# A change to a kernel

A Trainium2 kernel in Tile. Each change is traced through the code before it is run; then its result is given, and at the end why.

## The inputs

From the reference program:

~~~python
D_MODEL = 1024
BATCH = 1
SEQ = 256
DEPTH = 2
N_A_LAYERS = DEPTH // 2
N_B_LAYERS = DEPTH - N_A_LAYERS
HEAD_DIM = 64
SB_HEADS = D_MODEL // HEAD_DIM
SWA_Q_HEADS = D_MODEL // HEAD_DIM
SWA_KV_HEADS = 4
SWA_GROUP = SWA_Q_HEADS // SWA_KV_HEADS
WINDOW = 128
Q_BLOCK = 128
D_FF = 2816
ROPE_THETA = 10000.0
RMS_EPS = 1e-6
FFN_RES_SCALE = 0.5
kernel_name = "yoco_stickbreak_swa_sink_macaron"
_drawn_inputs = setup_inputs
def setup_inputs(seed: int = 0) -> dict:
    key = jax.random.key(seed)
    ks = jax.random.split(key, 20)
    f32 = jnp.float32
    def w(k, shape, fan_in):
        return jax.random.normal(k, shape, f32) * (fan_in ** -0.5)
    def gain(k, shape):
        return 1.0 + 0.02 * jax.random.normal(k, shape, f32)
    return {
        "x": jax.random.normal(ks[0], (BATCH, SEQ, D_MODEL), f32),
        "ffn1_norm": gain(ks[1], (DEPTH, D_MODEL)),
        "ffn1_w_in": w(ks[2], (DEPTH, D_MODEL, 2 * D_FF), D_MODEL),
        "ffn1_w_out": w(ks[3], (DEPTH, D_FF, D_MODEL), D_FF),
        "mix_norm": gain(ks[4], (DEPTH, D_MODEL)),
        "ffn2_norm": gain(ks[5], (DEPTH, D_MODEL)),
        "ffn2_w_in": w(ks[6], (DEPTH, D_MODEL, 2 * D_FF), D_MODEL),
        "ffn2_w_out": w(ks[7], (DEPTH, D_FF, D_MODEL), D_FF),
        "sb_w_qkv": w(ks[8], (N_A_LAYERS, D_MODEL, 3 * SB_HEADS * HEAD_DIM), D_MODEL),
        "sb_w_o": w(ks[9], (N_A_LAYERS, SB_HEADS * HEAD_DIM, D_MODEL), SB_HEADS * HEAD_DIM),
        "kv_norm": gain(ks[10], (D_MODEL,)),
        "kv_w": w(ks[11], (D_MODEL, 2 * SWA_KV_HEADS * HEAD_DIM), D_MODEL),
        "swa_w_q": w(ks[12], (N_B_LAYERS, D_MODEL, SWA_Q_HEADS * HEAD_DIM), D_MODEL),
        "swa_sinks": 0.5 * jax.random.normal(ks[13], (N_B_LAYERS, SWA_Q_HEADS), f32),
        "swa_w_o": w(ks[14], (N_B_LAYERS, SWA_Q_HEADS * HEAD_DIM, D_MODEL), SWA_Q_HEADS * HEAD_DIM),
        "final_norm": gain(ks[15], (D_MODEL,)),
    }
def setup_inputs(seed=0):
    import zlib
    import numpy as np
    out = dict(_drawn_inputs(seed))
    spreads = {}
    factors = {'ffn1_norm': 4.679,
     'mix_norm': 4.036,
     'ffn2_norm': 5.643,
     'kv_norm': 8.0,
     'swa_sinks': 31.089,
     'final_norm': 8.177}
    for name, (base, spread) in spreads.items():
        noise = np.random.default_rng([zlib.crc32(name.encode()), seed]).standard_normal(out[name].shape)
        drawn = base * np.exp(spread * noise) if base else spread * noise
        out[name] = __import__('jax').numpy.asarray(drawn.astype(out[name].dtype))
    for name, factor in factors.items():
        out[name] = (out[name] * factor).astype(out[name].dtype)
    return out
~~~

## The kernel

This version passes the check below.

~~~python
from contextlib import ExitStack
import concourse.bass as bass
import concourse.tile as tile
from concourse import bass_utils, mybir
from concourse.masks import make_identity
from concourse._compat import with_exitstack
F32 = mybir.dt.float32
F32R = mybir.dt.float32r
BF16 = mybir.dt.bfloat16
AF = mybir.ActivationFunctionType
ALU = mybir.AluOpType
AX = mybir.AxisListType
P = 128
D = 1024
KD = D // P
NT = 2
S = NT * P
DFF = 2816
KF = DFF // P
HD = 64
H = 16
KVH = 4
EPS = 1e-6
NEG = -1.0e30
Y_A = (3600, 3900, 3100)
Y_FREE = 900
Y_KV = 700
Y_UA = 4100
Y_UB = (4500, 4500)
Y_QK = 1000
G_TP = 3
Y_QT = (4000, 1200)
Y_KT = 3500
Y_O = 3700
Y_INTO = 2000
Y_B = (1700, 2300, 2200, 1500)
Y_ST = (3500, 1500, 700)
Y_SG = (700, 600)
Y_SQ0 = 300
Y_SQ = 1700
Y_POW = 500
Y_NAT = (3000, 2500)
PAIRS = 5
RAWS = 3
PIECE = 512
EVERY = 1000
SOLO = 0
TAIL = 4
ORDER_O = [((0, 1, 2, 3), (0, 1, 2, 3, 4, 5)), ((4, 5, 6, 7), (0, 1, 2, 3, 4, 5))]
ORDER_OB = [((0, 1, 2, 3), (0, 1, 2, 3, 4, 5)), ((4, 5, 6, 7), (0, 1, 2, 3, 4, 5))]
V1_AT = 3
HOLD = 0
TAIL_N = 8
N_KV = 1
ORDER_FFN = [(t, [k]) for k in range(KF - TAIL_N) for t in range(NT)] + [(t, list(range(KF - TAIL_N, KF))) for t in range(NT)]
@with_exitstack
def kernel_body(
    ctx: ExitStack,
    tc: tile.TileContext,
    x, ffn1_norm, ffn1_w_in, ffn1_w_out, mix_norm, ffn2_norm, ffn2_w_in, ffn2_w_out,
    sb_w_qkv, sb_w_o, kv_norm, kv_w, swa_w_q, swa_sinks, swa_w_o, final_norm,
    rope, out,
):
    nc = tc.nc
    PE, ACT, DVE, POOL = nc.tensor, nc.scalar, nc.vector, nc.gpsimd
    def sb(name, bufs, **kw):
        return ctx.enter_context(tc.tile_pool(name=name, bufs=bufs, **kw))
    ctx.enter_context(tc.manual_schedule(engines={getattr(mybir.EngineType, e) for e in ("PE", "Activation", "DVE", "Pool")}))
    const = sb("const", 1)
    hpool = sb("hpool", 1)
    npool = sb("npool", 2)
    xtp = sb("xtp", 1)
    rawp = sb("rawp", RAWS)
    pairp = sb("pairp", PAIRS)
    kvp = sb("kvp", 1)
    psum = sb("psum", 3, space=bass.MemoryType.PSUM)
    def bank(name):
        return psum.tile([P, 512], F32, name=name, tag="bank", bufs=6)
    def tp(name):
        return psum.tile([P, 512], F32, name=name, tag="tp", bufs=2)
    class Weave:
        def __init__(self):
            self.time, self.chains, self.inside, self.critical = 0.0, [], False, 0
        def spend(self, ns):
            self.time += ns
            if not self.inside:
                for c in list(self.chains):
                    while c in self.chains and c[0] <= self.time:
                        self.step(c)
                stream.pump()
        def step(self, c):
            was, self.inside = self.inside, True
            try:
                c[0] = self.time + next(c[1])
            except StopIteration:
                self.chains.remove(c)
            self.inside = was
        def start(self, gen):
            c = [self.time, gen]
            self.chains.append(c)
            self.step(c)
            return c
        def wait_for(self, cond):
            while not cond():
                c = min(self.chains, key=lambda c: c[0])
                self.time = max(self.time, c[0])
                self.step(c)
                if not self.inside:
                    stream.pump()
        def wait(self, *cs):
            self.wait_for(lambda: not any(c in self.chains for c in cs))
        def until(self, *cs):
            while any(c in self.chains for c in cs):
                yield 200
    class Stream:
        def __init__(self):
            self.plan, self.tiles = [], []
            self.loads, self.taken, self.free = 0, 0, [0.0] * PAIRS
            self.work, self.next, self.hold = None, 0.0, False
        def add(self, src, a, b, uses):
            self.plan.append((src, a, b, uses))
        def load(self, most=1000):
            while self.loads < most and self.loads < len(self.plan) and self.loads < len(self.tiles) + RAWS - (self.work is not None):
                src, a, b, uses = self.plan[self.loads]
                raw = None
                if src is not None:
                    raw = rawp.tile([P, a, b], F32, name="raw", tag="raw")
                    if self.loads == 1:
                        for i in range(0, a, 2):
                            nc.sync.dma_start(out=raw[:, i:i + 2], in_=src[:, i:i + 2])
                    elif self.loads:
                        nc.sync.dma_start(out=raw, in_=src)
                self.plan[self.loads] = (raw, a, b, uses)
                self.loads += 1
        def split(self, n):
            raw, a, b, uses = self.plan[n]
            hi = pairp.tile([P, a, b], F32R, name="w_hi", tag="hi")
            lo = pairp.tile([P, a, b], F32R, name="w_lo", tag="lo")
            self.tiles.append([hi, lo, uses])
            if raw is None:
                return
            r, h_, l_ = [w.rearrange("p a b -> p (a b)") for w in (raw, hi, lo)]
            prev = None
            if n == 0:
                for i in range(0, a * b, PIECE):
                    now = slice(i, i + PIECE)
                    ACT.copy(out=h_[:, now], in_=r[:, now])
                    POOL.tensor_sub(out=l_[:, now], in0=r[:, now], in1=h_[:, now].bitcast(F32))
                    yield
                return
            for i in range(0, a * b + PIECE, PIECE):
                if prev:
                    eng = POOL if i == PIECE and n >= SOLO and not weave.critical else DVE
                    eng.tensor_sub(out=l_[:, prev], in0=r[:, prev], in1=h_[:, prev].bitcast(F32))
                if i < a * b:
                    prev = slice(i, i + PIECE)
                    ACT.copy(out=h_[:, prev], in_=r[:, prev])
                    yield
        def piece(self, now=True):
            if self.work is None:
                if not self.free or len(self.tiles) == len(self.plan) or (not now and self.free[0] > weave.time):
                    return False
                self.free.pop(0)
                self.load()
                self.work = self.split(len(self.tiles))
            try:
                next(self.work)
            except StopIteration:
                self.work = None
                self.load()
            return True
        def pump(self):
            while not self.hold and self.next <= weave.time and self.piece(False):
                self.next = max(self.next, weave.time - 1500) + EVERY
            self.next = max(self.next, weave.time - 1500)
        def take(self):
            n = self.taken
            self.taken += 1
            while len(self.tiles) <= n or (len(self.tiles) == n + 1 and self.work is not None):
                assert self.piece(), "no room for the next weight tile"
            return self.tiles[n]
        def used(self, tile_):
            tile_[2] -= 1
            if tile_[2] == 0:
                self.free.append(weave.time + Y_FREE)
    weave, stream = Weave(), Stream()
    busy = [0]
    def room(n):
        return busy[0] + n <= 6
    def grab(n):
        while not room(n):
            yield 200
        busy[0] += n
    def mm(ps, lhsT, rhs, start, stop):
        PE.matmul(ps, lhsT=lhsT, rhs=rhs, start=start, stop=stop, skip_group_check=True)
    def cols(n, passes=1):
        weave.spend(passes * max(n, 256) / 2.4)
    hT = hpool.tile([P, KD, S], F32, name="hT")
    hN = hpool.tile([P, NT, D], F32, name="hN")
    grow = const.tile([64, P], F32, name="grow")
    gcol = const.tile([P, 64], F32, name="gcol")
    norms = [(ffn1_norm, 16), (mix_norm, 16), (ffn2_norm, 16), (kv_norm, 8)]
    def gain_rows(i):
        vec, n = norms[i]
        src = vec.rearrange("l (m p) -> (l m) p", p=P) if n == 16 else vec.rearrange("(m p) -> m p", p=P)
        nc.sync.dma_start(out=grow[16 * i:16 * i + n, :], in_=src)
    def gain(i, layer=0):
        return gcol[:, 16 * i + 8 * layer:16 * i + 8 * layer + 8]
    xs = x[0].rearrange("(t p) d -> p t d", p=P)
    def load_x(c):
        nc.sync.dma_start(out=hN[:, :, 256 * c:256 * c + 256], in_=xs[:, :, 256 * c:256 * c + 256])
    gain_rows(0)
    load_x(0)
    ident = const.tile([P, P], F32, name="ident")
    make_identity(nc, ident)
    identb = const.tile([P, P], BF16, name="identb")
    POOL.tensor_copy(out=identb, in_=ident)
    mhalf = const.tile([P, 1], F32, name="mhalf")
    POOL.memset(mhalf, -0.5)
    def triangle(name, base, sign, value, dt):
        f = const.tile([P, P], F32, name=name + "_f", tag="tri_f", bufs=2)
        POOL.memset(f, 0.0)
        POOL.affine_select(out=f, in_=f, compare_op=ALU.is_ge, fill=value, base=base,
                           pattern=[[-sign, P]], channel_multiplier=sign)
        m = const.tile([P, P], dt, name=name)
        POOL.tensor_copy(out=m, in_=f)
        return m
    mask_sb = triangle("mask_sb", -1, -1, NEG, BF16)
    mask_win = const.tile([P, S], F32, name="mask_win")
    POOL.memset(mask_win, 0.0)
    for i, (base, sign) in enumerate(((-1, -1), (0, 1))):
        POOL.affine_select(out=mask_win[:, i * P:(i + 1) * P], in_=mask_win[:, i * P:(i + 1) * P],
                           compare_op=ALU.is_ge, fill=NEG, base=base, pattern=[[-sign, P]],
                           channel_multiplier=sign)
    ntri = triangle("ntri", -1, -1, -1.0, F32R)
    onesf = const.tile([P, P], F32, name="onesf", tag="tri_f", bufs=2)
    POOL.memset(onesf, -1.0)
    ones = const.tile([P, P], F32, name="ones")
    POOL.memset(ones, 1.0)
    nones = const.tile([P, P], F32R, name="nones")
    POOL.tensor_copy(out=nones, in_=onesf)
    def half(j):
        return slice(j * 512, (j + 1) * 512)
    class Norm:
        def __init__(self, xT_, g):
            self.xh, self.xl = xT_
            self.g, self.made = g, [None] * KD
            self.acc = npool.tile([P, 2, S], F32, name="sq_acc", tag="sq_acc", bufs=1)
            self.rb = npool.tile([P, S], F32, name="rb", tag="rb")
            self.root = None
        def square(self, k):
            sq = self.acc if k == 0 else npool.tile([P, 2, S], F32, name="sq", tag="sq")
            ACT.activation(out=sq, in_=hT[:, k:k + 2], func=AF.Square, scale=1.0 / 32.0)
            if k:
                (DVE if k == KD - 2 else POOL).tensor_add(out=self.acc, in0=self.acc, in1=sq)
            if k == KD - 2:
                self.root = weave.start(self.roots())
        def roots(self):
            yield Y_ST[0]
            ps = bank("mean")
            for t in range(NT):
                for i in range(2):
                    mm(ps[:, t:t + 1], self.acc[:, i, t * P:(t + 1) * P], ones[:, 0:1], t + i == 0, i == 1)
            base = npool.tile([P, NT], F32, name="base", tag="base")
            DVE.tensor_scalar(out=base, in0=ps[:, 0:NT], scalar1=EPS, scalar2=None, op0=ALU.add)
            self.rs = npool.tile([P, NT], F32, name="rs", tag="rs")
            POOL.tensor_tensor(out=self.rs, in0=base, in1=mhalf.to_broadcast([P, NT]), op=ALU.pow)
            weave.critical = 0
            yield Y_ST[1]
            diag = npool.tile([P, S], F32, name="diag", tag="diag", bufs=1)
            for t in range(NT):
                ts_ = slice(t * P, (t + 1) * P)
                DVE.tensor_scalar(out=diag[:, ts_], in0=ident, scalar1=self.rs[:, t:t + 1], scalar2=None, op0=ALU.mult)
            yield Y_ST[2]
            ps = bank("root")
            for t in range(NT):
                ts_ = slice(t * P, (t + 1) * P)
                mm(ps[:, ts_], ones, diag[:, ts_], t == 0, t == 1)
            cols(S, 4)
            DVE.tensor_copy(out=self.rb, in_=ps[:, 0:S])
    def scaled_parts(xh, xl, g, k):
        ACT.mul(out=xh[:, k], in_=hT[:, k], mul=g[:, k:k + 1])
        DVE.scalar_tensor_tensor(out=xl[:, k], in0=hT[:, k], scalar=g[:, k:k + 1], in1=xh[:, k].bitcast(F32),
                                 op0=ALU.mult, op1=ALU.subtract)
    def split_to(hi, lo, src):
        ACT.copy(out=hi, in_=src)
        DVE.tensor_sub(out=lo, in0=src, in1=hi.bitcast(F32))
    def transposes(ps, srcs):
        for i, src in enumerate(srcs):
            PE.transpose(out=ps[:, i * P:(i + 1) * P], in_=src, identity=ident)
            cols(P)
    def quarters(ps):
        return ps.rearrange("p (a b) -> p a b", a=4)
    def mm3(ps, w, k, sl, xh, xl, first, last, stand):
        for i, (wp, xp) in enumerate(((w[0], xh), (w[1], xh), (w[0], xl))):
            pair = (wp[:, k, sl], xp) if stand else (xp, wp[:, k, sl])
            mm(ps, *pair, first and i == 0, last and i == 2)
        stream.used(w)
        cols(ps.shape[-1], 3)
    def new_xT(pool, name):
        return (pool.tile([P, KD, S], F32R, name=name + "_h", bufs=1),
                pool.tile([P, KD, S], F32R, name=name + "_l", bufs=1))
    def by_k(w):
        return w.rearrange("(k p) n -> p k n", p=P)
    every = slice(None)
    def dense512(ps, t, xT_, made, w):
        xh, xl = xT_
        ts_ = slice(t * P, (t + 1) * P)
        for k in range(KD):
            weave.wait(made[k])
            mm3(ps, w[k // 4], k % 4, every, xh[:, k, ts_], xl[:, k, ts_], k == 0, k == KD - 1, False)
    def dense_T(ps, pair, fs, norm, by_k=False):
        jk = [(j, k) for j in range(2) for k in range(KD)]
        for j, k in sorted(jk, key=lambda x: x[1]) if by_k else jk:
            weave.wait(norm.made[k])
            mm3(ps[:, j * S:(j + 1) * S], pair[j], k, fs, norm.xh[:, k], norm.xl[:, k],
                j == 0 and k == 0, k == KD - 1, True)
    def plan512(wv, c):
        for i in range(2):
            stream.add(wv[:, 4 * i:4 * i + 4, c:c + 512], 4, 512, 8)
    def plan256(wv, c):
        stream.add(wv[:, :, c:c + 256], KD, 256, 16)
    def plan_out(w, uses=16):
        wv = by_k(w)
        for k in range(0, wv.shape[1], 2):
            stream.add(wv[:, k:k + 2, :], 2, D, uses)
    def plan_ffn(w_in, w_out, then=None, uses=16):
        wv = by_k(w_in)
        for n, c in enumerate(range(0, DFF, 256)):
            if n == N_KV and then:
                then()
            plan256(wv, c)
            plan256(wv, DFF + c)
        plan_out(w_out, uses)
    def plan_all():
        plan_ffn(ffn1_w_in[0], ffn1_w_out[0])
        wv = by_k(sb_w_qkv[0])
        plan512(wv, 2 * D)
        for g in range(4):
            if g == V1_AT:
                plan512(wv, 2 * D + 512)
            plan256(wv, 256 * g)
            plan256(wv, D + 256 * g)
        if V1_AT == 4:
            plan512(wv, 2 * D + 512)
        plan_out(sb_w_o[0])
        plan_ffn(ffn2_w_in[0], ffn2_w_out[0])
        stream.add(None, KD, S, 2 * KD)
        plan_ffn(ffn1_w_in[1], ffn1_w_out[1], lambda: plan512(by_k(kv_w), 0))
        plan512(by_k(swa_w_q[0]), 0)
        plan512(by_k(swa_w_q[0]), 512)
        plan_out(swa_w_o[0])
        plan_ffn(ffn2_w_in[1], ffn2_w_out[1], uses=8)
    def out_proj(ah, al, nk, scale, norm, order, ready):
        acc, wt = {}, {}
        def mms(k, m):
            if k not in wt:
                wt[k] = wt[k + 1] = stream.take()
            weave.wait(*ready(k))
            if m // 2 not in acc:
                weave.wait_for(lambda: room(1))
                busy[0] += 1
                acc[m // 2] = bank(f"acc{m // 2}")
            mm3(acc[m // 2][:, m % 2 * S:(m % 2 + 1) * S], wt[k], k % 2, slice(m * P, (m + 1) * P),
                ah[:, k], al[:, k], k == 0 and m % 2 == 0, k == nk - 1, True)
        def finish(i):
            ms = slice(2 * i, 2 * i + 2)
            DVE.scalar_tensor_tensor(out=hT[:, ms], in0=two(acc[i]), scalar=scale, in1=hT[:, ms],
                                     op0=ALU.mult, op1=ALU.add)
            busy[0] -= 1
            weave.critical = 1
            for m in (2 * i, 2 * i + 1):
                scaled_parts(norm.xh, norm.xl, norm.g, m)
            norm.square(2 * i)
            return
            yield
        for ms, ks in order:
            for k in ks:
                for m in ms:
                    mms(k, m)
        stream.next += HOLD
        for i in range(KD // 2):
            for k in range(ks[-1] + 1, nk):
                for m in (2 * i, 2 * i + 1):
                    mms(k, m)
            norm.made[2 * i] = norm.made[2 * i + 1] = weave.start(finish(i))
        return norm
    def out_last(ah, al, scale, g):
        acc, done = [None, None], [[], []]
        wt = {}
        hg = [hT.rearrange("p k s -> p (k s)")[:, t * D:(t + 1) * D] for t in range(NT)]
        def mms(t, k, halves=(0, 1)):
            if k not in wt:
                wt[k] = wt[k + 1] = stream.take()
            if acc[t] is None:
                acc[t] = [bank(f"acc{t}{j}") for j in range(2)]
            ts_ = slice(t * P, (t + 1) * P)
            for j in halves:
                mm3(acc[t][j], wt[k], k % 2, half(j), ah[:, k, ts_], al[:, k, ts_], k == 0, k == KF - 1, False)
        def finish(t):
            ssq = npool.tile([P, 2], F32, name="ssq", tag="ssq")
            for j in range(2):
                while j not in done[t]:
                    yield 50
                hs = hN[:, t, half(j)]
                DVE.scalar_tensor_tensor(out=hs, in0=acc[t][j], scalar=scale, in1=hs, op0=ALU.mult, op1=ALU.add)
                sq = npool.tile([P, 512], BF16, name="sq_n", tag="sq")
                ACT.activation(out=sq, in_=hs, func=AF.Square, scale=1.0 / 32.0, accum_out=ssq[:, j:j + 1])
                DVE.tensor_mul(out=hg[t][:, half(j)], in0=hs, in1=g[:, half(j)])
                weave.critical = 1
            yield Y_SQ
            base = npool.tile([P, 1], F32, name="base", tag="base1")
            DVE.scalar_tensor_tensor(out=base, in0=ssq[:, 0:1], scalar=EPS, in1=ssq[:, 1:2],
                                     op0=ALU.add, op1=ALU.add)
            rstd = npool.tile([P, 1], F32, name="rstd", tag="rstd")
            POOL.tensor_tensor(out=rstd, in0=base, in1=mhalf, op=ALU.pow)
            weave.critical = 0
            yield Y_POW
            for j in range(2):
                hs = hg[t][:, half(j)]
                if j == 0:
                    DVE.tensor_scalar(out=hs, in0=hs, scalar1=rstd, scalar2=None, op0=ALU.mult)
                else:
                    ACT.mul(out=hs, in_=hs, mul=rstd)
                nc.sync.dma_start(out=out[0, t * P:(t + 1) * P, half(j)], in_=hs)
        chains = []
        for t, ks in ORDER_FFN:
            last = ks[-1] == KF - 1
            for k in ks[:-2] if last else ks:
                mms(t, k)
            if last:
                for j in range(2):
                    for k in ks[-2:]:
                        mms(t, k, (j,))
                    done[t].append(j)
                    if j == 0:
                        chains.append(weave.start(finish(t)))
        return chains
    def ffn(pool, norm, then=None, first=None):
        hh = pool.tile([P, KF, S], F32R, name="aT_h")
        hl = pool.tile([P, KF, S], F32R, name="aT_l")
        def act_T(f, ps):
            yield from weave.until(norm.root)
            sg = pool.tile([P, 2 * S], F32, name="sg", tag="sg", bufs=2)
            DVE.tensor_mul(out=two(sg), in0=two(ps), in1=norm.rb.unsqueeze(1).to_broadcast([P, 2, S]))
            ACT.activation(out=sg[:, 0:S], in_=sg[:, 0:S], func=AF.Silu)
            yield Y_SG[0]
            POOL.tensor_mul(out=sg[:, 0:S], in0=sg[:, 0:S], in1=sg[:, S:2 * S])
            yield Y_SG[1]
            split_to(hh[:, f], hl[:, f], sg[:, 0:S])
            yield 700
        for n in range(KF // 2):
            if n == N_KV and then:
                then()
            ps = [None, None]
            if n or first is None:
                pair = [stream.take(), stream.take()]
            else:
                ps = [bank("gu_ps") for _ in range(2)]
                pair = []
                for j in range(2):
                    for k in range(KD):
                        if j == 0:
                            first(k)
                        if k == 0:
                            pair.append(stream.tiles[0] if j == 0 else stream.take())
                        for b in range(2):
                            mm3(ps[b][:, j * S:(j + 1) * S], pair[j], k, slice(b * P, (b + 1) * P), norm.xh[:, k],
                                norm.xl[:, k], j == 0 and k == 0, k == KD - 1, True)
            for b in range(2):
                if ps[b] is None:
                    ps[b] = tp("gu_ps")
                    dense_T(ps[b], pair, slice(b * P, (b + 1) * P), norm, n + b == 0)
                c = weave.start(act_T(2 * n + b, ps[b]))
        return hh, hl, lambda k: [c] if k == KF - 1 else []
    xT = new_xT(xtp, "xT")
    def av(ops, par, w, v):
        rs = slice(par * HD, (par + 1) * HD)
        for i in range(2):
            vs = v(i)
            mm(ops[rs, i * S:(i + 1) * S], vs[0], w[:, i * S:(i + 1) * S], i == 0, False)
            mm(ops[rs, i * S + P:(i + 1) * S], vs[1], w[:, 512 + i * P:512 + (i + 1) * P], False, i == 1)
            cols(384, 4)
    def two(ap):
        return ap.rearrange("p (i q) -> p i q", i=2)
    def twice(m):
        return m.unsqueeze(1).to_broadcast([P, 2, P])
    def stick_breaking(pool, oh, ol, norm):
        v = [hN[:, t] for t in range(NT)]
        table = []
        def value(j, t, ps):
            yield from weave.until(norm.root)
            ACT.mul(out=v[t][:, 512 * j:512 * (j + 1)], in_=ps, mul=norm.rs[:, t:t + 1])
            have.append(j)
        def values(j):
            w = [stream.take(), stream.take()]
            for t in range(NT):
                ps = bank("v_ps") if j == 0 else tp("v_ps")
                dense512(ps, t, xT, norm.made, w)
                weave.start(value(j, t, ps))
        ops = [None] * 4
        have = []
        def heads(g, par, qT, kT):
            n = 2 * g + par
            if n >= 2:
                yield from weave.until(chains[n - 2])
            rs = slice(par * HD, (par + 1) * HD)
            yield from grab(2)
            z0, z1 = bank("z0"), bank("z1")
            for i in range(2):
                mm(z0[:, i * S:(i + 1) * S], kT[rs, i, 0:P], qT[rs, i, :], i == 0, False)
            for i in range(2):
                mm(z1[:, i * P:(i + 1) * P], kT[rs, i, P:S], qT[rs, i, P:S], i == 0, False)
            mm(two(z0)[:, :, 0:P], identb, twice(mask_sb), False, False)
            mm(two(z1[:, 0:S]), identb, twice(mask_sb), False, True)
            cols(768, 4)
            cols(512)
            e = pool.tile([P, 768], F32, name="e")
            if not table:
                table.append(ACT.preload_act_table_set("natural_log_exp_and_others"))
            parts = ((z0, e[:, 0:512]), (z1[:, 0:S], e[:, 512:768]))
            for zp, ep in parts:
                ACT.activation(out=ep, in_=zp, func=AF.Abs)
            ACT.activation(out=e, in_=e, func=AF.Exp, scale=-1.0)
            ACT.activation(out=e, in_=e, func=AF.Ln, bias=1.0)
            yield Y_A[0]
            for zp, ep in parts:
                DVE.scalar_tensor_tensor(out=ep, in0=zp, scalar=0.0, in1=ep, op0=ALU.max, op1=ALU.add)
            sh = pool.tile([P, 768], F32R, name="sp_h")
            sl = pool.tile([P, 768], F32R, name="sp_l")
            DVE.tensor_copy(out=sh, in_=e)
            DVE.tensor_sub(out=sl, in0=e, in1=sh.bitcast(F32))
            yield Y_A[1]
            for s_ in (sh, sl):
                mm(z0, ntri, s_[:, 0:512], False, False)
                mm(two(z0)[:, :, P:S], nones, two(s_[:, 512:768]), False, s_ is sl)
                mm(z1[:, 0:S], ntri, s_[:, 512:768], False, s_ is sl)
                cols(1024)
            for zp, ep in parts:
                ACT.activation(out=ep, in_=zp, func=AF.Exp)
            busy[0] -= 2
            yield Y_A[2]
            while len(have) < 2 * (g // 2 + 1):
                yield 200
            if par == 0:
                if g < 3:
                    yield from grab(1)
                ops[g] = (bank if g < 3 else tp)("o_ps")
            else:
                yield from weave.until(chains[n - 1])
            av(ops[g], par, e, lambda i: [v[t][:, (4 * g + 2 * i + par) * HD:(4 * g + 2 * i + par + 1) * HD]
                                          for t in range(NT)])
            if par == 1:
                split_to(oh[:, 2 * g:2 * g + 2], ol[:, 2 * g:2 * g + 2], two(ops[g]))
                busy[0] -= g < 3
                yield Y_O
        chains = []
        values(0)
        for g in range(4):
            if g == V1_AT:
                values(1)
            pair = (stream.take(), stream.take())
            qT = pool.tile([P, 2, S], F32, name="qT")
            kT = pool.tile([P, 2, S], F32, name="kT")
            for b in range(2):
                ps = tp("qk_ps")
                dense_T(ps, pair, slice(b * P, (b + 1) * P), norm)
                weave.wait(norm.root)
                DVE.scalar_tensor_tensor(out=qT[:, b], in0=ps[:, 0:S], scalar=0.125, in1=norm.rb,
                                         op0=ALU.mult, op1=ALU.mult)
                DVE.tensor_mul(out=kT[:, b], in0=ps[:, S:2 * S], in1=norm.rb)
            for par in range(2):
                chains.append(None)
                chains[-1] = weave.start(delayed(Y_QK + Y_UA * par, heads(g, par, qT, kT)))
        if V1_AT == 4:
            values(1)
        return chains
    def delayed(ns, gen):
        yield ns
        yield from gen
    def rotary(dst, tmp, src, t, table, nh):
        cos = rp[:, t, table].unsqueeze(1).to_broadcast([P, nh, HD])
        sin = rp[:, t, table + 1].unsqueeze(1).to_broadcast([P, nh, HD])
        DVE.tensor_mul(out=tmp[:, :, 0:32], in0=src[:, :, 32:64], in1=sin[:, :, 0:32])
        DVE.tensor_mul(out=tmp[:, :, 32:64], in0=src[:, :, 0:32], in1=sin[:, :, 32:64])
        DVE.tensor_mul(out=dst, in0=src, in1=cos)
        DVE.tensor_add(out=dst, in0=dst, in1=tmp)
    kT_s = kvp.tile([P, KVH, S], F32, name="kT_s")
    v_s = kvp.tile([P, NT, KVH * HD], F32, name="v_s")
    def shared_kv(g, norm):
        xkv = stream.take()
        def into():
            yield Y_INTO
            for k in range(KD):
                scaled_parts(*xkv[0:2], g, k)
                yield Y_KV
        def keys(t, ps):
            yield from weave.until(norm.root)
            rs = norm.rs[:, t:t + 1]
            ACT.mul(out=v_s[:, t], in_=ps[:, 256:512], mul=rs)
            room = hN[:, t]
            kr = room[:, 0:512].rearrange("p (n a d) -> p n a d", n=KVH, a=2)
            tmp, k_ = [room[:, c:c + 256].rearrange("p (n d) -> p n d", n=KVH) for c in (512, 768)]
            ACT.mul(out=room[:, 768:1024], in_=ps[:, 0:256], mul=rs)
            yield 700
            rotary(kr[:, :, 0, :], tmp, k_, t, 0, KVH)
            DVE.tensor_copy(out=kr[:, :, 1, :], in_=kr[:, :, 0, :])
            yield Y_KT
            tps = tp("kT_ps")
            transposes(tps, [kr[:, g].rearrange("p a d -> p (a d)") for g in range(KVH)])
            ACT.copy(out=kT_s[:, :, t * P:(t + 1) * P], in_=quarters(tps))
        mine = weave.start(into())
        def products():
            w = [stream.take(), stream.take()]
            weave.wait(mine)
            for t in range(NT):
                ps = tp("kv_ps")
                dense512(ps, t, xkv[0:2], norm.made, w)
                for _ in range(KD):
                    stream.used(xkv)
                weave.start(keys(t, ps))
        return products
    def sliding_window(pool, oh, ol, norm):
        qT = pool.tile([P, KD, S], F32, name="qT_s", bufs=1)
        def queries(j, t, ps):
            qr = pool.tile([P, 8, HD], F32, name="qr")
            tmp = pool.tile([P, 8, HD], F32, name="qr_t", bufs=1)
            q_ = pool.tile([P, 8, HD], F32, name="q_", bufs=1)
            yield from weave.until(norm.root)
            ACT.mul(out=q_.rearrange("p n d -> p (n d)"), in_=ps, mul=norm.rs[:, t:t + 1])
            rotary(qr, tmp, q_, t, 2, 8)
            yield Y_QT[0]
            tps = tp("qT_ps")
            transposes(tps, [qr[:, 2 * i:2 * i + 2].rearrange("p a d -> p (a d)") for i in range(4)])
            ACT.copy(out=qT[:, 4 * j:4 * j + 4, t * P:(t + 1) * P], in_=quarters(tps))
            yield Y_QT[1]
        ops = [None] * 4
        pts = {}
        def heads(g, par, qs):
            n = 2 * g + par
            yield from weave.until(*qs)
            while n >= 3 and n - 3 not in pts:
                yield 200
            rs = slice(par * HD, (par + 1) * HD)
            yield from grab(2)
            z0, z1 = bank("zs0"), bank("zs1")
            for i in range(2):
                mm(z0[:, i * S:(i + 1) * S], qT[rs, 2 * g + i, P:S], kT_s[rs, g, :], i == 0, False)
            for i in range(2):
                mm(z1[:, i * P:(i + 1) * P], qT[rs, 2 * g + i, 0:P], kT_s[rs, g, 0:P], i == 0, False)
            cols(768, 4)
            heads_ = [4 * g + 2 * i + par for i in range(2)]
            m = pool.tile([P, 4], F32, name="m", bufs=4)
            e = pool.tile([P, 768], F32, name="es_p", bufs=3)
            views = [(i, z0[:, i * S:(i + 1) * S], e[:, i * S:(i + 1) * S], mask_win) for i in range(2)]
            views += [(2 + i, z1[:, i * P:(i + 1) * P], e[:, 512 + i * P:512 + (i + 1) * P], mask_win[:, P:S])
                      for i in range(2)]
            for i, src, dst, mask in views:
                DVE.tensor_tensor_reduce(out=dst, in0=src, in1=mask, scale=1.0,
                                         scalar=sinks[:, heads_[i % 2]:heads_[i % 2] + 1],
                                         op0=ALU.add, op1=ALU.max, accum_out=m[:, i:i + 1])
            busy[0] -= 2
            nm = pool.tile([P, 4], F32, name="nm", bufs=4)
            DVE.tensor_scalar(out=nm, in0=m, scalar1=-1.0, scalar2=None, op0=ALU.mult)
            es = pool.tile([P, 4], F32, name="es", bufs=4)
            sk = sinks[:, heads_[0]:heads_[1] + 1:2].unsqueeze(1).to_broadcast([P, 2, 2])
            DVE.tensor_tensor(out=two(es), in0=sk, in1=two(m), op=ALU.subtract)
            yield Y_B[0]
            sm = pool.tile([P, 4], F32, name="sm", bufs=4)
            for i, src, dst, mask in views:
                ACT.activation(out=dst, in_=dst, func=AF.Exp, bias=nm[:, i:i + 1], accum_out=sm[:, i:i + 1])
            ACT.activation(out=es, in_=es, func=AF.Exp)
            yield Y_B[1]
            DVE.tensor_add(out=sm, in0=sm, in1=es)
            DVE.reciprocal(out=sm, in_=sm)
            for i, src, dst, mask in views:
                DVE.tensor_scalar(out=dst, in0=dst, scalar1=sm[:, i:i + 1], scalar2=None, op0=ALU.mult)
            yield Y_B[2]
            yield from grab(2)
            pt = [bank(f"pt{i}") for i in range(2)]
            for i in range(2):
                q0 = slice(512 + i * P, 512 + (i + 1) * P)
                k0, k1 = slice(i * S, i * S + P), slice(i * S + P, (i + 1) * S)
                PE.transpose(out=pt[0][:, k0], in_=e[:, q0], identity=ident)
                PE.transpose(out=pt[0][:, k1], in_=e[:, k0], identity=ident)
                PE.transpose(out=pt[1][:, i * P:(i + 1) * P], in_=e[:, k1], identity=ident)
                cols(768)
            w = pool.tile([P, 768], F32, name="ws")
            ACT.copy(out=w[:, 0:512], in_=pt[0])
            DVE.tensor_copy(out=w[:, 512:768], in_=pt[1][:, 0:S])
            busy[0] -= 2
            pts[n] = True
            yield Y_B[3]
            if par == 0:
                if g < G_TP:
                    yield from grab(1)
                ops[g] = (bank if g < G_TP else tp)("os_ps")
            else:
                yield from weave.until(chains[n - 1])
            av(ops[g], par, w, lambda i: [v_s[:, t, g * HD:(g + 1) * HD] for t in range(NT)])
            if par == 1:
                split_to(oh[:, 2 * g:2 * g + 2], ol[:, 2 * g:2 * g + 2], two(ops[g]))
                busy[0] -= g < G_TP
                yield Y_O
        qs = {}
        chains = []
        for j in range(2):
            w = [stream.take(), stream.take()]
            for t in range(NT):
                ps = bank("q_ps") if j == 0 else tp("q_ps")
                dense512(ps, t, xT, norm.made, w)
                qs[j, t] = weave.start(queries(j, t, ps))
            for n in range(4 * j, 4 * j + 4):
                chains.append(None)
                chains[-1] = weave.start(delayed(Y_UB[j] * (n % 4), heads(n // 2, n % 2, (qs[j, 0], qs[j, 1]))))
        return chains
    def phase(fn, bufs=2):
        with tc.tile_pool(name="phase", bufs=bufs, reuse_waits="tile") as pool:
            return fn(pool)
    def one(pool, name):
        return pool.tile([P, KD, S], F32R, name=name, bufs=1)
    plan_all()
    stream.load(1)
    w0 = by_k(ffn1_w_in[0])
    for c in range(4):
        if c:
            load_x(c)
        nc.sync.dma_start(out=stream.plan[0][0][:, 2 * c:2 * c + 2], in_=w0[:, 2 * c:2 * c + 2, 0:256])
    stream.load()
    def gains(n):
        ps = tp("gain_ps")
        PE.transpose(out=ps[:, 0:n], in_=grow[0:n, :], identity=ident[0:n, 0:n])
        DVE.tensor_copy(out=gcol[:, 0:n], in_=ps[:, 0:n])
    norm = Norm(xT, gain(0))
    begun = []
    def begin(k):
        c = (k + 1) // 2
        if c in begun or c == 4:
            return
        begun.append(c)
        stream.piece()
        ps = tp("x_ps")
        ks = (2 * c, 2 * c + 1)
        transposes(ps, [hN[:, t, k * P:(k + 1) * P] for k in ks for t in range(NT)])
        if c == 0:
            gains(16)
        DVE.tensor_copy(out=hT[:, 2 * c:2 * c + 2], in_=two(ps))
        for k in ks:
            scaled_parts(norm.xh, norm.xl, norm.g, k)
            norm.made[k] = None
        if c == 3:
            stream.taken = 1
            stream.hold = False
            weave.start(squares())
    def squares():
        for k in range(0, KD, 2):
            yield Y_SQ0
            norm.square(k)
    stream.hold = True
    sinks = const.tile([P, H], F32, name="sinks")
    rp = const.tile([P, NT, 4, HD], F32, name="rp")
    for i in range(1, 4):
        gain_rows(i)
    nc.sync.dma_start(out=sinks, in_=swa_sinks[0].unsqueeze(0).to_broadcast([P, H]))
    nc.sync.dma_start(out=rp, in_=rope.rearrange("(t p) c d -> p t c d", p=P))
    def ffn_phase(norm, g, then=None, first=None):
        def run(pool):
            hh, hl, ready = ffn(pool, norm, then, first)
            if first:
                gains(56)
            return out_proj(hh, hl, KF, 0.5, Norm(xT, g), [(range(KD), range(KF - TAIL))], ready)
        return phase(run, 1)
    def mix_phase(norm, mix, g, order):
        def run(pool):
            oh, ol = one(pool, "o_h"), one(pool, "o_l")
            chains = mix(pool, oh, ol, norm)
            return out_proj(oh, ol, KD, 1.0, Norm(xT, g), order, lambda k: chains[2 * (k // 2):2 * (k // 2) + 2])
        return phase(run)
    norm = ffn_phase(norm, gain(1), first=begin)
    norm = mix_phase(norm, stick_breaking, gain(2), ORDER_O)
    norm = ffn_phase(norm, gain(0, 1))
    norm = ffn_phase(norm, gain(1, 1), then=shared_kv(gain(3), norm))
    norm = mix_phase(norm, sliding_window, gain(2, 1), ORDER_OB)
    def last_phase(pool):
        g_fin = kT_s.rearrange("p g s -> p (g s)")
        nc.sync.dma_start(out=g_fin, in_=final_norm.unsqueeze(0).to_broadcast([P, D]))
        def natural():
            yield Y_NAT[0]
            for t in range(NT):
                for j in range(2):
                    ps = bank("h_ps")
                    transposes(ps, [hT[:, k, t * P:(t + 1) * P] for k in range(4 * j, 4 * j + 4)])
                    ACT.copy(out=hN[:, t, half(j)], in_=ps)
                    yield Y_NAT[1]
        def begin_natural():
            nat.append(weave.start(natural()))
        nat = []
        hh, hl, ready = ffn(pool, norm, begin_natural)
        weave.wait(*nat, *ready(KF - 1))
        weave.wait(*out_last(hh, hl, 0.5, g_fin))
    phase(last_phase, 1)
_INS = ['x', 'ffn1_norm', 'ffn1_w_in', 'ffn1_w_out', 'mix_norm', 'ffn2_norm', 'ffn2_w_in', 'ffn2_w_out',
        'sb_w_qkv', 'sb_w_o', 'kv_norm', 'kv_w', 'swa_w_q', 'swa_sinks', 'swa_w_o', 'final_norm']
_OUTS = [((1, S, D), 'float32')]
def _rope():
    import numpy as np
    half = HD // 2
    inv = (10000.0 ** (-np.arange(half, dtype=np.float64) / half)).astype(np.float32)
    ang = (np.arange(S, dtype=np.float32)[:, None] * inv[None, :]).astype(np.float64)
    cos = np.concatenate([np.cos(ang)] * 2, axis=1)
    sin = np.concatenate([-np.sin(ang), np.sin(ang)], axis=1)
    return np.ascontiguousarray(np.stack([cos, sin, cos / 8, sin / 8], axis=1).astype(np.float32))
def kernel(**inputs):
    import numpy as _np
    import concourse.bacc as _bacc
    import concourse.tile as _tile
    from concourse import mybir as _mybir
    from concourse.bass_utils import run_bass_kernel_spmd as _run
    nc = _bacc.Bacc("TRN2", target_bir_lowering=False, num_devices=1)
    arrays, args = {}, []
    given = [(name, inputs[name]) for name in _INS] + [("rope", _rope())]
    for name, a in given:
        a = _np.ascontiguousarray(a)
        arrays[f"in_{name}_dram"] = a
        args.append(nc.dram_tensor(f"in_{name}_dram", a.shape, _mybir.dt.from_np(a.dtype), kind="ExternalInput").ap())
    for i, (shape, dtype) in enumerate(_OUTS):
        dt = _mybir.dt.from_np(_np.dtype(dtype))
        args.append(nc.dram_tensor(f"out_{i}_dram", shape, dt, kind="ExternalOutput").ap())
    with _tile.TileContext(nc, schedule_with_timeline_sim=True) as tc:
        kernel_body(tc, *args)
    r = _run(nc, [arrays], core_ids=[0])
    return r.results[0]["out_0_dram"]
~~~

## The check

Each version is built for the chip and then run in the instruction-level simulator with its race detector on. The run must end, and the outputs must be finite and agree with the reference within bounds. A version can fail by a data race, a semaphore race, a deadlock, NaN or inf, wrong values, a read of memory that it has not written, or a refusal by the build. The simulator fills memory that was never written with NaN and refuses most reads of bytes that still belong to an earlier tile. Tile gives a tile its slot at its first write; tiles of one tag take their slots in the order in which the code first writes them, while other ready work may be reordered; a deadlock over slots is found when the kernel is built.

## Change 1, to the kernel above

~~~diff
--- before.py
+++ after.py
@@ -34,7 +34,7 @@
 Y_O = 3700
 Y_INTO = 2000
 Y_B = (1700, 2300, 2200, 1500)
-Y_ST = (3500, 1500, 700)
+Y_ST = (5000, 1500, 700)
 Y_SG = (700, 600)
 Y_SQ0 = 300
 Y_SQ = 1700
@@ -50,6 +50,8 @@
 ORDER_OB = [((0, 1, 2, 3), (0, 1, 2, 3, 4, 5)), ((4, 5, 6, 7), (0, 1, 2, 3, 4, 5))]
 V1_AT = 3
 HOLD = 0
+WARM = 10
+WARM2 = 4
 TAIL_N = 8
 N_KV = 1
 ORDER_FFN = [(t, [k]) for k in range(KF - TAIL_N) for t in range(NT)] + [(t, list(range(KF - TAIL_N, KF))) for t in range(NT)]
@@ -142,8 +144,8 @@
             r, h_, l_ = [w.rearrange("p a b -> p (a b)") for w in (raw, hi, lo)]
             prev = None
             if n == 0:
-                for i in range(0, a * b, PIECE):
-                    now = slice(i, i + PIECE)
+                for i in range(0, a * b, b):
+                    now = slice(i, i + b)
                     ACT.copy(out=h_[:, now], in_=r[:, now])
                     POOL.tensor_sub(out=l_[:, now], in0=r[:, now], in1=h_[:, now].bitcast(F32))
                     yield
@@ -209,36 +211,20 @@
     xs = x[0].rearrange("(t p) d -> p t d", p=P)
     def load_x(c):
         nc.sync.dma_start(out=hN[:, :, 256 * c:256 * c + 256], in_=xs[:, :, 256 * c:256 * c + 256])
-    gain_rows(0)
-    load_x(0)
+    for c in range(2):
+        nc.sync.dma_start(out=hN[:, :, c * P:(c + 1) * P], in_=xs[:, :, c * P:(c + 1) * P])
+        if c == 0:
+            gain_rows(0)
+    warm = const.tile([P, 1], BF16, name="warm")
+    DVE.memset(warm, 1.0)
+    ACT.preload_act_table_set("silu_and_others")
+    def warm_up(n):
+        ps = bank("warm_ps")
+        for i in range(n):
+            mm(ps[:, 0:S], warm.to_broadcast([P, P]), warm.to_broadcast([P, S]), i == 0, i == n - 1)
+    warm_up(WARM)
     ident = const.tile([P, P], F32, name="ident")
     make_identity(nc, ident)
-    identb = const.tile([P, P], BF16, name="identb")
-    POOL.tensor_copy(out=identb, in_=ident)
-    mhalf = const.tile([P, 1], F32, name="mhalf")
-    POOL.memset(mhalf, -0.5)
-    def triangle(name, base, sign, value, dt):
-        f = const.tile([P, P], F32, name=name + "_f", tag="tri_f", bufs=2)
-        POOL.memset(f, 0.0)
-        POOL.affine_select(out=f, in_=f, compare_op=ALU.is_ge, fill=value, base=base,
-                           pattern=[[-sign, P]], channel_multiplier=sign)
-        m = const.tile([P, P], dt, name=name)
-        POOL.tensor_copy(out=m, in_=f)
-        return m
-    mask_sb = triangle("mask_sb", -1, -1, NEG, BF16)
-    mask_win = const.tile([P, S], F32, name="mask_win")
-    POOL.memset(mask_win, 0.0)
-    for i, (base, sign) in enumerate(((-1, -1), (0, 1))):
-        POOL.affine_select(out=mask_win[:, i * P:(i + 1) * P], in_=mask_win[:, i * P:(i + 1) * P],
-                           compare_op=ALU.is_ge, fill=NEG, base=base, pattern=[[-sign, P]],
-                           channel_multiplier=sign)
-    ntri = triangle("ntri", -1, -1, -1.0, F32R)
-    onesf = const.tile([P, P], F32, name="onesf", tag="tri_f", bufs=2)
-    POOL.memset(onesf, -1.0)
-    ones = const.tile([P, P], F32, name="ones")
-    POOL.memset(ones, 1.0)
-    nones = const.tile([P, P], F32R, name="nones")
-    POOL.tensor_copy(out=nones, in_=onesf)
     def half(j):
         return slice(j * 512, (j + 1) * 512)
     class Norm:
@@ -458,15 +444,12 @@
             else:
                 ps = [bank("gu_ps") for _ in range(2)]
                 pair = []
-                for j in range(2):
-                    for k in range(KD):
-                        if j == 0:
-                            first(k)
-                        if k == 0:
-                            pair.append(stream.tiles[0] if j == 0 else stream.take())
-                        for b in range(2):
-                            mm3(ps[b][:, j * S:(j + 1) * S], pair[j], k, slice(b * P, (b + 1) * P), norm.xh[:, k],
-                                norm.xl[:, k], j == 0 and k == 0, k == KD - 1, True)
+                first(ps, pair)
+                pair.append(stream.take())
+                for k in range(KD):
+                    for b in range(2):
+                        mm3(ps[b][:, S:2 * S], pair[1], k, slice(b * P, (b + 1) * P), norm.xh[:, k],
+                            norm.xl[:, k], False, k == KD - 1, True)
             for b in range(2):
                 if ps[b] is None:
                     ps[b] = tp("gu_ps")
@@ -487,7 +470,7 @@
         return m.unsqueeze(1).to_broadcast([P, 2, P])
     def stick_breaking(pool, oh, ol, norm):
         v = [hN[:, t] for t in range(NT)]
-        table = []
+        ACT.preload_act_table_set("natural_log_exp_and_others")
         def value(j, t, ps):
             yield from weave.until(norm.root)
             ACT.mul(out=v[t][:, 512 * j:512 * (j + 1)], in_=ps, mul=norm.rs[:, t:t + 1])
@@ -516,8 +499,6 @@
             cols(768, 4)
             cols(512)
             e = pool.tile([P, 768], F32, name="e")
-            if not table:
-                table.append(ACT.preload_act_table_set("natural_log_exp_and_others"))
             parts = ((z0, e[:, 0:512]), (z1[:, 0:S], e[:, 512:768]))
             for zp, ep in parts:
                 ACT.activation(out=ep, in_=zp, func=AF.Abs)
@@ -538,6 +519,8 @@
                 cols(1024)
             for zp, ep in parts:
                 ACT.activation(out=ep, in_=zp, func=AF.Exp)
+            if n == 7:
+                ACT.preload_act_table_set("silu_and_others")
             busy[0] -= 2
             yield Y_A[2]
             while len(have) < 2 * (g // 2 + 1):
@@ -622,6 +605,7 @@
         return products
     def sliding_window(pool, oh, ol, norm):
         qT = pool.tile([P, KD, S], F32, name="qT_s", bufs=1)
+        ACT.preload_act_table_set("natural_log_exp_and_others")
         def queries(j, t, ps):
             qr = pool.tile([P, 8, HD], F32, name="qr")
             tmp = pool.tile([P, 8, HD], F32, name="qr_t", bufs=1)
@@ -670,6 +654,8 @@
             for i, src, dst, mask in views:
                 ACT.activation(out=dst, in_=dst, func=AF.Exp, bias=nm[:, i:i + 1], accum_out=sm[:, i:i + 1])
             ACT.activation(out=es, in_=es, func=AF.Exp)
+            if n == 7:
+                ACT.preload_act_table_set("silu_and_others")
             yield Y_B[1]
             DVE.tensor_add(out=sm, in0=sm, in1=es)
             DVE.reciprocal(out=sm, in_=sm)
@@ -725,38 +711,81 @@
     for c in range(4):
         if c:
             load_x(c)
-        nc.sync.dma_start(out=stream.plan[0][0][:, 2 * c:2 * c + 2], in_=w0[:, 2 * c:2 * c + 2, 0:256])
+        for ks in (slice(2 * c, 2 * c + 2),) if c else (slice(0, 1), slice(1, 2)):
+            nc.sync.dma_start(out=stream.plan[0][0][:, ks], in_=w0[:, ks, 0:256])
     stream.load()
     def gains(n):
         ps = tp("gain_ps")
         PE.transpose(out=ps[:, 0:n], in_=grow[0:n, :], identity=ident[0:n, 0:n])
         DVE.tensor_copy(out=gcol[:, 0:n], in_=ps[:, 0:n])
     norm = Norm(xT, gain(0))
-    begun = []
     def begin(k):
-        c = (k + 1) // 2
-        if c in begun or c == 4:
-            return
-        begun.append(c)
+        ps = xps.pop(k)
+        DVE.tensor_copy(out=hT[:, k], in_=ps[:, 0:S])
+        ACT.mul(out=norm.xh[:, k], in_=hT[:, k], mul=norm.g[:, k:k + 1])
         stream.piece()
-        ps = tp("x_ps")
-        ks = (2 * c, 2 * c + 1)
-        transposes(ps, [hN[:, t, k * P:(k + 1) * P] for k in ks for t in range(NT)])
-        if c == 0:
-            gains(16)
-        DVE.tensor_copy(out=hT[:, 2 * c:2 * c + 2], in_=two(ps))
-        for k in ks:
-            scaled_parts(norm.xh, norm.xl, norm.g, k)
-            norm.made[k] = None
-        if c == 3:
-            stream.taken = 1
-            stream.hold = False
-            weave.start(squares())
+        DVE.scalar_tensor_tensor(out=norm.xl[:, k], in0=hT[:, k], scalar=norm.g[:, k:k + 1],
+                                 in1=norm.xh[:, k].bitcast(F32), op0=ALU.mult, op1=ALU.subtract)
+    xps = {}
+    def turn(k):
+        xps[k] = (tp if k % 2 else bank)("x_ps")
+        transposes(xps[k], [hN[:, t, k * P:(k + 1) * P] for t in range(NT)])
+    def first_products(ps, pair):
+        for k in range(KD):
+            if k == 0:
+                gains(16)
+                turn(0)
+                turn(1)
+                begin(0)
+                warm_up(WARM2)
+            if k + 1 < KD:
+                begin(k + 1)
+            if k == 0:
+                pair.append(stream.tiles[0])
+            wh, wl = pair[0][0:2]
+            for w, xp in ((wh, norm.xh), (wh, norm.xl), (wl, norm.xh)):
+                for b in range(2):
+                    mm(ps[b][:, 0:S], w[:, k, b * P:(b + 1) * P], xp[:, k], k == 0 and w is wh and xp is norm.xh,
+                       k == KD - 1 and w is wl)
+            cols(S, 6)
+            if k + 2 < KD:
+                turn(k + 2)
+        for _ in range(2 * KD):
+            stream.used(pair[0])
+        stream.taken = 1
+        stream.hold = False
+        weave.start(squares())
     def squares():
         for k in range(0, KD, 2):
             yield Y_SQ0
             norm.square(k)
     stream.hold = True
+    identb = const.tile([P, P], BF16, name="identb")
+    POOL.tensor_copy(out=identb, in_=ident)
+    mhalf = const.tile([P, 1], F32, name="mhalf")
+    POOL.memset(mhalf, -0.5)
+    def triangle(name, base, sign, value, dt):
+        f = const.tile([P, P], F32, name=name + "_f", tag="tri_f", bufs=2)
+        POOL.memset(f, 0.0)
+        POOL.affine_select(out=f, in_=f, compare_op=ALU.is_ge, fill=value, base=base,
+                           pattern=[[-sign, P]], channel_multiplier=sign)
+        m = const.tile([P, P], dt, name=name)
+        POOL.tensor_copy(out=m, in_=f)
+        return m
+    mask_sb = triangle("mask_sb", -1, -1, NEG, BF16)
+    mask_win = const.tile([P, S], F32, name="mask_win")
+    POOL.memset(mask_win, 0.0)
+    for i, (base, sign) in enumerate(((-1, -1), (0, 1))):
+        POOL.affine_select(out=mask_win[:, i * P:(i + 1) * P], in_=mask_win[:, i * P:(i + 1) * P],
+                           compare_op=ALU.is_ge, fill=NEG, base=base, pattern=[[-sign, P]],
+                           channel_multiplier=sign)
+    ntri = triangle("ntri", -1, -1, -1.0, F32R)
+    onesf = const.tile([P, P], F32, name="onesf", tag="tri_f", bufs=2)
+    POOL.memset(onesf, -1.0)
+    ones = const.tile([P, P], F32, name="ones")
+    POOL.memset(ones, 1.0)
+    nones = const.tile([P, P], F32R, name="nones")
+    POOL.tensor_copy(out=nones, in_=onesf)
     sinks = const.tile([P, H], F32, name="sinks")
     rp = const.tile([P, NT, 4, HD], F32, name="rp")
     for i in range(1, 4):
@@ -776,7 +805,7 @@
             chains = mix(pool, oh, ol, norm)
             return out_proj(oh, ol, KD, 1.0, Norm(xT, g), order, lambda k: chains[2 * (k // 2):2 * (k // 2) + 2])
         return phase(run)
-    norm = ffn_phase(norm, gain(1), first=begin)
+    norm = ffn_phase(norm, gain(1), first=first_products)
     norm = mix_phase(norm, stick_breaking, gain(2), ORDER_O)
     norm = ffn_phase(norm, gain(0, 1))
     norm = ffn_phase(norm, gain(1, 1), then=shared_kv(gain(3), norm))
~~~

### Trace

1. Hunks in order.
 - `Y_ST[0]` goes 3500 → 5000: emission time of the `mean` matmuls.
 - `WARM`, `WARM2` added.
 - `split(0)` cuts by `b` = 256: 8 pieces instead of 4.
 - `hN` columns 0:256 arrive by two 128-column DMAs; new BF16 tile `warm` [P,1]; a table preload; `warm_up` on tag `bank`; constants leave this place.
 - `ffn` calls `first(ps, pair)`, then loops over `ps[b][:, S:2S]`.
 - A table preload moves in `stick_breaking` and one is added in `sliding_window`, with others after the `n == 7` exps.
 - The first weight DMA splits into k=0 and k=1.
 - `begin`, `turn`, `first_products` replace the old `begin`; the constants reappear after `stream.hold = True`.

2. Who writes the first bytes? `load_x(c)` covers columns 256..1023 for c=1..3, and the two new DMAs cover 0:128 and 128:256, so `hN` is whole. `raw[:, ks]` gets k=0, 1, then 2:4, 4:6, 6:8. `gain_rows(0)` still fills `grow[0:16]` before `gains(16)`. Nothing is left unwritten.

3. Does each k meet its weight piece? Piece i covers flat 256k..256k+255, which is row k of `[P, 8, 256]`. `begin(k)` calls `stream.piece()` once. `begin(0)` takes a free entry, starts `split(0)`, appends `tiles[0]` and writes k=0. `begin(1)` comes before the k=0 matmuls, and at k the call is `begin(k+1)`. At k=3 pieces 0..4 exist, and at k=6 `begin(7)` writes piece 7. At k=7 nothing is needed. `pair.append(stream.tiles[0])` follows `begin(0)`, so it exists.

4. Does `xps.pop(k)` always find its tile? `turn(0)` and `turn(1)` precede `begin(0)`. Iteration k ends with `turn(k+2)`, and iteration k+1 pops k+2. The last is `turn(7)` at k=5, popped at k=6. Two transposes fill columns 0:256, exactly what `ps[:, 0:S]` reads, with t=0 then t=1 as `hT[:, k]` expects.

5. PSUM slots. First writes on `bank`: warm (10 matmuls), x0, warm2, gu0, gu1, x2, x4, x6, then mean and root. The warm tiles have no reader and free after their PE writes. x0 frees at the `begin(0)` copy. Live peak near k=2 is gu0, gu1 and one x tile, below 6. On `tp`: gain, x1, x3, x5, x7. x3 needs the gain copy or the x1 copy, both earlier in the DVE order and fed by earlier PE work. No cycle forms.

6. Accumulation flags. In `ps[b]`, start is true only for k=0 with `wh` and `norm.xh`. The Trainium skill's PSUM page says that such a matmul clears the bits of its whole bank on the quadrants written, so columns S:2S have clear bits. The second loop passes first=False, so its first matmul there overwrites and later ones add. Columns 0:S are untouched by it. The three products are hi·hi, hi·lo, lo·hi, as in `mm3`. Stop falls on `wl` at k=7. The sum is unchanged up to order.

7. Stream counters. `stream.used(pair[0])` runs 16 times against uses=16. `taken = 1` precedes the first `take()`. That call has n=1: the first `piece()` ends split 0 and clears `work`, and later ones run split 1 to its end. The pair[1] loop makes 2·8 = 16 uses.

8. Could `act_T` run before `norm.root` is set, reading an unwritten `rb`? `squares` starts at T=0, after the first loop. Each `mm3` of 256 columns spends 320 ns; squares run at 320, 640, 960 and 1280, and the last starts `roots`. The second loop ends at 5120, so `norm.root` is set before the first `act_T`.

9. Does 5000 ns put root matmuls behind a matmul that waits on them? First FFN: roots starts at 1280 and resumes from 6280, emitting mean at about 6400, diag at about 8000, root at about 8960. n=1 takes both `tp` slots over 5120..15360; n=2 would wait for `act_T(2)` but is emitted after 15360. Closed. Later FFNs: n=0 takes both `tp` slots until 10240, while roots, started near 0, emits mean at about 5120, diag at about 6700 and root at about 7700. The n=1 matmuls, or the `kv_ps` products, come later on the PE.

10. The same shift in the mixers. `stick_breaking` puts two `v_ps` in `bank` over 10240 ns; with mean and root that is 4 slots, and `weave.wait(norm.root)` stands before `qT`. In `sliding_window`, j=0 uses two `bank` tiles and the `tp` tiles of j=1 begin at 10240, after root. The query transposes follow about 4000 ns later, each `tp` tile drained by an ACT copy whose inputs are already issued. No wait points forward.

11. Moved constants. `ones`, `mhalf`, `identb`, `mask_sb`, `ntri`, `nones` are closures or later reads. Their POOL instructions are now traced after `load()` yet before `ffn_phase(norm, gain(1), first=first_products)` runs, hence before any reader. `ident` stays before `gains`. `tri_f` still has three users over two buffers in the old order, each finished by its copy.

12. `warm` operands. `DVE.memset(warm, 1.0)` writes the column before the PE reads. `to_broadcast([P, P])` gives a stationary step of 0. The tensor-engine page gives column steps -1023 to 1024 for fast weight load, which includes 0. Both operands are BF16 from partition 0, output FP32 in one bank. `mm` and `bank` are defined above the call. Result finite (128·10) and unread. SBUF growth is one padded small tile.

13. Table loads. The ScalarE page warns that a missing function yields a wrong smooth result, but says that a back-end pass places a load before each activation that needs one. Removing the `table` guard only moves a preload. If n=6's exps came after n=7's, that pass would cover them. The name `"silu_and_others"` is not listed by the Trainium skill; it has the form of the listed sets, and nothing printed contradicts it.

14. Forecast: every buffer, flag and counter closes. The riskiest access is the second-half accumulation into `ps[b][:, S:2 * S]` with no start of its own, closed by the k=0 start in `first_products`, which clears the bits of the bank. The longer root delay closes because root is emitted before the next `tp` reuse. What remains is builder acceptance of the zero-step stationary operand and the set name.

Verdict before the run: it passes the check (chance of passing: 87 in 100).

### Result

The version deadlocked.

~~~text
DeadlockException: Deadlock detected!
Tile sg_478 (needed by I-479, InstTensorTensor from kernel.py::431) is waiting for a slot of tag 'sg' (without tag= or offset=, a tile's tag is its name) of pool 'phase' (bufs=2); all of that tag's slots are held by sg_453, sg_456.
Tile raw_538 (needed by I-539, InstDMACopy from kernel.py::134) is waiting for a slot of tag 'raw' (without tag= or offset=, a tile's tag is its name) of pool 'rawp' (bufs=3); all of that tag's slots are held by raw_358, raw_391, raw_468.
Tile gu_ps_552 (needed by I-553, InstMatmult from kernel.py::197) is waiting for a slot of tag 'tp' of pool 'psum' (bufs=2); all of that tag's slots are held by gu_ps_393, gu_ps_481.
If the tiles on a line above must be live at the same time, raise bufs= for their tag or give some of them another tag.
  line 858, in kernel: with _tile.TileContext(nc, schedule_with_timeline_sim=True) as tc:
~~~

## Trying a fix

`sg_453` and `sg_456` belong to `act_T(0)` and `act_T(1)`, `sg_478` to `act_T(2)`. From the end of the first loop, `Y_ST[0]` = 5000 puts mean at 6400, diag at 8000 and root at 8960; `cols(S, 4)` moves time to 9387, where both `act_T` write `sg`. Their multiplies follow at 10347, their splits at 10987. `act_T(2)` starts at 10667, so I-479 precedes on DVE the `split_to` subtractions that release its slot. With 3500 the splits come at 9387. `gu_ps_552` needs I-479 to release `gu_ps_393`; `raw_538` likely waits on later DVE splits. A repair can emit the old tile's last reader first. Waiting in `act_T` for the chain two back keeps 5000 and covers every FFN; a third `sg` buffer costs 2048 scarce bytes.

~~~diff
--- before.py
+++ after.py
@@ -426,6 +426,7 @@
         hh = pool.tile([P, KF, S], F32R, name="aT_h")
         hl = pool.tile([P, KF, S], F32R, name="aT_l")
+        acts = []
         def act_T(f, ps):
-            yield from weave.until(norm.root)
+            yield from weave.until(norm.root, *acts[max(f - 2, 0):max(f - 1, 0)])
             sg = pool.tile([P, 2 * S], F32, name="sg", tag="sg", bufs=2)
             DVE.tensor_mul(out=two(sg), in0=two(ps), in1=norm.rb.unsqueeze(1).to_broadcast([P, 2, S]))
@@ -456,4 +457,5 @@
                     dense_T(ps[b], pair, slice(b * P, (b + 1) * P), norm, n + b == 0)
                 c = weave.start(act_T(2 * n + b, ps[b]))
+                acts.append(c)
         return hh, hl, lambda k: [c] if k == KF - 1 else []
     xT = new_xT(xtp, "xT")
~~~

`act_T(2)` now writes `sg` at about 11947, after the split of `act_T(0)` and its closing 700. It still empties `gu_ps_393` before the third `tp` use at 15787, so no wait points forward. Later chains start 5120 apart and finish within about 3000, so the added wait normally finds its chain gone. No space is added. The remaining risk is a fault that the build had not reached, in the table loads, the warm tiles or the results. Chance of passing: 83 in 100.

The patched version passed the check.

The pass confirms that waiting for the chain two back removes the slot cycle. The patched version was not run on a chip. The patch cures the fault and keeps 5000. It waits past the split, through the closing 700, so `act_T(2)` is emitted later than its slot requires. That `raw_538` is a consequence was inferred, marked likely.

## Why change 1 failed

A tag's slot is reused only after the old tile's last use, and under `manual_schedule` the order on each engine it names is the traced order. The second half is read from the code, and the pass bears it out, since the patch changes only when `act_T` is traced. Under `manual_schedule`, a write that waits for a reader traced behind it on its own engine, one that it names, can never start.

Before the change, `Y_ST[0]` was 3500 and `squares` began inside the first product loop, so the early splits were traced well before the next `sg` write.

On a chip. The build stops while the instructions are being ordered, so no program exists and nothing reaches a chip.

On a chip. The build stops while the instructions are being ordered, so no program exists and nothing reaches a chip.

The trace in hindsight. Step 9 was wrong. It says "n=2 would wait for `act_T(2)` but is emitted after 15360. Closed." It tested only the PSUM tag `tp` and never the SBUF tag `sg`, `bufs=2`. It also left out the 427 ns that `cols(S, 4)` adds inside `roots`.

Step 8 holds: `norm.root` is set before the first `act_T`. The count that step 9 owed begins there: `until` waits for that chain to end, so `act_T(0)` and `act_T(1)` resume only at 9387, and `Y_SG = (700, 600)` had to be added to that time. With 3500 in the same new layout the recount leaves room, though that combination was not run. Step 14's "every buffer, flag and counter closes" therefore fails, and so does its claim that the longer root delay closes.

The two doubts left in step 14, the zero-step operand and the set name, are not what the message reports. The patched version keeps both lines and passes.

To carry over. When a change moves an emission delay such as `Y_ST`, recompute for each rotating tag, SBUF tags included, whether the write that reuses a slot is emitted before the old tile's last use on the same engine, or whether that last use stands on another engine behind work that waits for the write. Include time spent inside the chains in that count.
